# A change to a kernel

A Trainium2 kernel in Tile for eight cores. Each change is traced through the code before it is run; then its result is given, and at the end why.

## The reference

~~~python
import jax, jax.numpy as jnp
from jax import lax
import numpy as np
D_MODEL = 1024
BATCH = 1
SEQ = 512
DEPTH = 2
CHUNK = 128
SGU_GROUPS = 8
SGU_WIDTH = D_MODEL
SGU_GROUP_DIM = SGU_WIDTH // SGU_GROUPS
SB_HEADS = 8
SB_HEAD_DIM = 128
SB_WIDTH = SB_HEADS * SB_HEAD_DIM
Q_BLOCK = 128
D_FF = 4 * D_MODEL
CONV_WIDTH = 3
N_MOD = 6
EPS = 1e-6
IN_COLS = 2 * SGU_WIDTH + 3 * SB_WIDTH + 2 * D_MODEL
kernel_name = "hybrid_sgu_stickbreaking_convffn_trunk"
def _rmsnorm(x, g):
    xf = x.astype(jnp.float32)
    y = xf * lax.rsqrt(jnp.mean(xf * xf, axis=-1, keepdims=True) + EPS)
    return (y * g.astype(jnp.float32)).astype(x.dtype)
def _layernorm(x, g):
    xf = x.astype(jnp.float32)
    mu = jnp.mean(xf, axis=-1, keepdims=True)
    var = jnp.mean(jnp.square(xf - mu), axis=-1, keepdims=True)
    return ((xf - mu) * lax.rsqrt(var + EPS) * g.astype(jnp.float32)).astype(x.dtype)
def _modulate(h, shift, scale):
    return h * (1.0 + scale[:, None, :]) + shift[:, None, :]
def _chunked_sgu(u, v, g_sgu, w_spatial, b_spatial):
    b, s, _ = v.shape
    vn = _layernorm(v, g_sgu)
    vc = vn.reshape(b, s // CHUNK, CHUNK, SGU_GROUPS, SGU_GROUP_DIM)
    causal = jnp.tril(jnp.ones((CHUNK, CHUNK), dtype=bool))
    w_masked = jnp.where(causal[None], w_spatial, 0.0).astype(v.dtype)
    f = jnp.einsum('gts,bcsgd->bctgd', w_masked, vc)
    f = f + jnp.transpose(b_spatial, (1, 0)).astype(v.dtype)[None, None, :, :, None]
    return u * f.reshape(b, s, SGU_WIDTH)
def _stick_breaking_attention(q, k, v):
    b, h, s, dh = q.shape
    nb = s // Q_BLOCK
    scale = SB_HEAD_DIM ** -0.5
    qf = q.astype(jnp.float32) * scale
    kf = k.astype(jnp.float32)
    vf = v.astype(jnp.float32)
    outs = []
    for i in range(nb):
        kv_len = (i + 1) * Q_BLOCK
        qb = qf[:, :, i * Q_BLOCK:kv_len]
        z = jnp.einsum('bhqd,bhkd->bhqk', qb, kf[:, :, :kv_len])
        q_pos = i * Q_BLOCK + jnp.arange(Q_BLOCK)
        mask = jnp.arange(kv_len)[None, :] < q_pos[:, None]
        log_1m_beta = jnp.where(mask, jax.nn.log_sigmoid(-z), 0.0)
        suffix = lax.cumsum(log_1m_beta, axis=3, reverse=True)
        attn = jnp.exp(jnp.where(mask, z + suffix, -jnp.inf))
        outs.append(jnp.einsum('bhqk,bhkd->bhqd', attn, vf[:, :, :kv_len]))
    out = jnp.concatenate(outs, axis=2)
    out = jnp.transpose(out, (0, 2, 1, 3)).reshape(b, s, h * dh)
    return out.astype(v.dtype)
def _token_mixer(h, w_in, g_sgu, w_spatial, b_spatial, w_a_out, w_b_out, w_o):
    b, s, _ = h.shape
    proj = h @ w_in
    split_at = np.cumsum([SGU_WIDTH, SGU_WIDTH, SB_WIDTH, SB_WIDTH, SB_WIDTH, D_MODEL])
    u_a, v_a, q_b, k_b, v_b, gate_a, gate_b = jnp.split(proj, split_at, axis=-1)
    y_a = _chunked_sgu(jax.nn.gelu(u_a, approximate=False), jax.nn.gelu(v_a, approximate=False),
                       g_sgu, w_spatial, b_spatial) @ w_a_out
    to_heads = lambda t: jnp.transpose(t.reshape(b, s, SB_HEADS, SB_HEAD_DIM), (0, 2, 1, 3))
    y_b = _stick_breaking_attention(to_heads(q_b), to_heads(k_b), to_heads(v_b)) @ w_b_out
    merged = jax.nn.sigmoid(gate_a) * y_a + jax.nn.sigmoid(gate_b) * y_b
    return merged @ w_o
def _conv_ffn(h, w_up, conv_w, conv_b, w_down):
    s = h.shape[1]
    up = h @ w_up
    up_p = jnp.pad(up, ((0, 0), (CONV_WIDTH - 1, 0), (0, 0)))
    conv = conv_b[None, None, :]
    for kk in range(CONV_WIDTH):
        conv = conv + conv_w[kk][None, None, :] * up_p[:, kk:kk + s, :]
    a, bval = jnp.split(conv, 2, axis=-1)
    return (jax.nn.gelu(a, approximate=True) * bval) @ w_down
def setup_float32(seed: int = 0) -> dict:
    key = jax.random.key(0)
    ks = jax.random.split(key, 20)
    L, D = DEPTH, D_MODEL
    nrm = lambda k, shape, sc: jax.random.normal(k, shape, jnp.float32) * sc
    return {
        "x": nrm(ks[0], (BATCH, SEQ, D), 1.0),
        "c": nrm(ks[1], (BATCH, D), 1.0),
        "w_ada": nrm(ks[2], (L, D, N_MOD * D), 0.1 * D ** -0.5),
        "b_ada": nrm(ks[3], (L, N_MOD * D), 0.05),
        "g_pre_mix": 1.0 + nrm(ks[4], (L, D), 0.05),
        "g_post_mix": 1.0 + nrm(ks[5], (L, D), 0.05),
        "g_pre_ffn": 1.0 + nrm(ks[6], (L, D), 0.05),
        "g_post_ffn": 1.0 + nrm(ks[7], (L, D), 0.05),
        "w_in": nrm(ks[8], (L, D, IN_COLS), D ** -0.5),
        "g_sgu": 1.0 + nrm(ks[9], (L, SGU_WIDTH), 0.05),
        "w_spatial": nrm(ks[10], (L, SGU_GROUPS, CHUNK, CHUNK), CHUNK ** -0.5),
        "b_spatial": 1.0 + nrm(ks[11], (L, SGU_GROUPS, CHUNK), 0.1),
        "w_a_out": nrm(ks[12], (L, SGU_WIDTH, D), SGU_WIDTH ** -0.5),
        "w_b_out": nrm(ks[13], (L, SB_WIDTH, D), SB_WIDTH ** -0.5),
        "w_o": nrm(ks[14], (L, D, D), D ** -0.5),
        "w_up": nrm(ks[15], (L, D, 2 * D_FF), D ** -0.5),
        "conv_w": nrm(ks[16], (L, CONV_WIDTH, 2 * D_FF), CONV_WIDTH ** -0.5),
        "conv_b": nrm(ks[17], (L, 2 * D_FF), 0.02),
        "w_down": nrm(ks[18], (L, D_FF, D), D_FF ** -0.5),
    }
def reference_float32(x, c, w_ada, b_ada, g_pre_mix, g_post_mix, g_pre_ffn, g_post_ffn,
              w_in, g_sgu, w_spatial, b_spatial, w_a_out, w_b_out, w_o,
              w_up, conv_w, conv_b, w_down):
    c_act = jax.nn.silu(c)
    for l in range(DEPTH):
        mod = c_act @ w_ada[l] + b_ada[l]
        shift_m, scale_m, gate_m, shift_f, scale_f, gate_f = jnp.split(mod, N_MOD, axis=-1)
        h = _modulate(_rmsnorm(x, g_pre_mix[l]), shift_m, scale_m)
        y = _token_mixer(h, w_in[l], g_sgu[l], w_spatial[l], b_spatial[l],
                         w_a_out[l], w_b_out[l], w_o[l])
        x = x + (1.0 + gate_m)[:, None, :] * _rmsnorm(y, g_post_mix[l])
        h = _modulate(_rmsnorm(x, g_pre_ffn[l]), shift_f, scale_f)
        y = _conv_ffn(h, w_up[l], conv_w[l], conv_b[l], w_down[l])
        x = x + (1.0 + gate_f)[:, None, :] * _rmsnorm(y, g_post_ffn[l])
    return x
_drawn_inputs = setup_float32
def setup_float32(seed=0):
    import zlib
    import numpy as np
    out = dict(_drawn_inputs(seed))
    spreads = {}
    factors = {}
    for name, (base, spread) in spreads.items():
        noise = np.random.default_rng([zlib.crc32(name.encode()), seed]).standard_normal(out[name].shape)
        drawn = base * np.exp(spread * noise) if base else spread * noise
        out[name] = __import__('jax').numpy.asarray(drawn.astype(out[name].dtype))
    for name, factor in factors.items():
        out[name] = (out[name] * factor).astype(out[name].dtype)
    return out
def setup_inputs():
    return {k: jnp.asarray(v).astype(jnp.bfloat16) for k, v in setup_float32(0).items()}
def reference(**inputs):
    out = reference_float32(**{k: v.astype(jnp.float32) for k, v in inputs.items()})
    return jax.tree.map(lambda v: v.astype(jnp.bfloat16), out)
~~~

## The kernel

This version passes the check below. Parts that the changes do not touch are left out, as marked.

~~~python
from contextlib import ExitStack
from itertools import zip_longest
import numpy as np
import ml_dtypes
import concourse.bass as bass
from concourse import mybir
C3 = ("core_a", "core_b", "hbm")
AF = mybir.ActivationFunctionType
ALU = mybir.AluOpType
BF = mybir.dt.bfloat16
F32 = mybir.dt.float32
I32 = mybir.dt.int32
EPS = 1e-6
GROUPS = [list(range(8))]
NOSYNC = mybir.DependencyInfo(mybir.DependencyClass.NoSync, mybir.DependencyReason.DATA)
SYNC = mybir.DependencyInfo(mybir.DependencyClass.Sync, mybir.DependencyReason.DATA)
def input_shard_spec():
    return {
        "w_a_out": (None, None, C3),
        "w_b_out": (None, None, C3),
        "w_o": (None, C3, None),
        "w_down": (None, C3, None),
        "w_spatial": (None, C3, None, None),
        "b_spatial": (None, C3, None),
        "g_sgu": (None, C3),
    }
# ... lines 27 to 37 left out
    hi = np.float32(ml_dtypes.bfloat16(EPS))
# ... lines 39 to 43 left out
def kernel(tc, ins, outs):
    nc = tc.nc
    pid = nc.sync.partition_id()
    V, S, P, T = nc.vector, nc.scalar, nc.gpsimd, nc.tensor
# ... lines 48 to 54 left out
    ):
        loads, depth, gate = [], [6], []
        def ld(out, in_):
            d = nc.sync.dma_start(out=out, in_=in_)
            if len(loads) >= depth[0]:
                tc.add_manual_dep(d.ins, loads[-depth[0]].ins.name, SYNC, reason="load depth")
            if gate:
                tc.add_manual_dep(d.ins, gate.pop().ins.name, SYNC, reason="load gate")
            loads.append(d)
            return d
        gathered = {n + str(l): xp.tile([128, 8, nt], F32, name=f"e_{n}{l}")
                    for l in range(2) for n, nt in (("a0", 2), ("a1", 4))}
        hmix, hffn, ufa, ata = ([xp.tile([128, 8, 256], BF, name=f"{n}{h}") for h in range(2)]
                                for n in ("hmix", "hffn", "ufa", "ata"))
        stall = [xp.tile([128, 8, 4], F32, name=f"sta{h}") for h in range(2)]
        rcm = [xp.tile([128, 2, 1024], BF, name=f"rcm{h}") for h in range(2)]
        landing = [*gathered.values(), *hmix, *hffn, *ufa, *ata, *stall, *rcm]
        cc = everything.enter_context(tc.collective(replica_groups=GROUPS, shared_outs=[t[:] for t in landing], sems=38))
        sems = iter(cc.sems)
        def exchange(out, in_, pattern, acquire, a2a=False, sizes=None):
            s = next(sems)
            inc = cc.remote_dma_broadcast_einops(out, in_, remote_sem=s, sizes=sizes, **{"rearrange" if a2a else "repeat": pattern})
            cc.wait_inc(s, inc, acquire=[acquire])
        ctab = nc.inline_tensor(_const_table(), name="ctab")
        cst = wp.tile([128, 128 * 9 + 80], BF, name="cst")
        crow = wp.tile([128, 8], BF, name="crow")
        ld(crow[:], ins["c"][0].rearrange("(p k) -> p k", k=8))
        ada0, ada1 = [None, None], [None, None]
        def load_ada0(l):
            ada0[l] = wp.tile([128, 8, 256], BF, name=f"ada0_{l}", tag="ada0")
            src = ins["w_ada"][l, :, 0:2048].rearrange("(p k) (r c) -> p k r c", k=8, r=8)
            ld(ada0[l][:], src[:, :, bass.ds(pid, 1), :].rearrange("p k r c -> p k (r c)"))
        def load_ada1(l):
            ada1[l] = wp.tile([128, 8, 512], BF, name=f"ada1_{l}", tag="ada1")
            src = ins["w_ada"][l, :, 2048:6144].rearrange("(p k) (r c) -> p k r c", k=8, r=8)
            for k in range(0, 8, 2):
                ld(ada1[l][:, k:k + 2], src[:, k:k + 2, bass.ds(pid, 1), :].rearrange("p k r c -> p k (r c)"))
        load_ada0(0)
        x0 = wp.tile([32, 2, 1024], BF, name="x0")
# ... lines 94 to 100 left out
        rows = wp.tile([64, 128], BF, name="rows")
        rows2 = wp.tile([128, 128], BF, name="rows2")
        cvr = wp.tile([16, 512], BF, name="cvr")
        wsp = wp.tile([128, 2, 128], BF, name="wsp")
        bsp = wp.tile([128, 2, 128], BF, name="bsp")
# ... lines 106 to 109 left out
        kon = wp.tile([128, 2], F32, name="kon")
# ... lines 111 to 114 left out
        win = [wp.tile([128, 8, 7, 128], BF, name=f"win{l}", tag=f"win{l}") for l in range(2)]
        wao = [wp.tile([128, 8, 128], BF, name=f"wao{l}") for l in range(2)]
        wbo = [wp.tile([128, 8, 128], BF, name=f"wbo{l}") for l in range(2)]
        woo = [wp.tile([128, 1024], BF, name=f"woo{l}") for l in range(2)]
        wup = [wp.tile([128, 8, 2, 512], BF, name="wup0"), None]
        wdn = [wp.tile([128, 4, 1024], BF, name=f"wdn{l}") for l in range(2)]
        def load_win(l, pieces):
            v = ins["w_in"][l].rearrange("(k p) (s r c) -> p k s r c", p=128, s=7, r=8)
            for s, k0, k1 in pieces:
                ld(win[l][:, k0:k1, s], v[:, k0:k1, s, bass.ds(pid, 1), :].rearrange("p k r c -> p k (r c)"))
        def load_mix(l):
            for w, nm in ((wao, "w_a_out"), (wbo, "w_b_out")):
                for k in (slice(0, 4), slice(4, 8)):
                    ld(w[l][:, k], ins[nm][l].rearrange("(k p) n -> p k n", p=128)[:, k])
            ld(woo[l][:], ins["w_o"][l])
        def load_ffn(l):
            if l == 1:
                wup[1] = wp.tile([128, 8, 2, 512], BF, name="wup1", tag="win0")
            v = ins["w_up"][l].rearrange("(k p) (s r c) -> p k s r c", p=128, s=2, r=8)
            for k in range(0, 8, 2):
                for s in range(2):
                    ld(wup[l][:, k:k + 2, s], v[:, k:k + 2, s, bass.ds(pid, 1), :].rearrange("p k r c -> p k (r c)"))
        def load_down(l):
            for j in range(4):
                ld(wdn[l][:, j:j + 1], ins["w_down"][l].rearrange("(j p) n -> p j n", p=128)[:, j:j + 1])
        depth[0] = 3
        rT = wp.tile([128, 64], F32, name="rT")
        rT2 = wp.tile([128, 98], F32, name="rT2")
        cvT = wp.tile([128, 16, 4], F32, name="cvT")
        wst = wp.tile([128, 2, 128], BF, name="wst")
        def small_first():
            pr2 = psm.tile([128, 98], F32, name="pr2", tag="ps")
            T.matmul(pr2[:], rows2[0:98, :], cst[0:98, 0:98], start=True, stop=True)
            S.activation(rT2[:], pr2[:], AF.Copy)
            pr = psm.tile([128, 64], F32, name="pr", tag="ps")
            T.matmul(pr[:], rows[:], cst[0:64, 0:64], start=True, stop=True)
            S.activation(rT[:], pr[:], AF.Copy)
        def small_wsp():
            pw = psm.tile([128, 2, 128], F32, name="pw", tag="ps")
            for l in range(2):
                T.matmul(pw[:, l], wsp[:, l], ident, start=True, stop=True)
            V.tensor_tensor(wst[:], pw[:], lower.unsqueeze(1).broadcast_to([128, 2, 128]), ALU.mult)
        def small_conv():
            pc = psm.tile([128, 4, 16], F32, name="pc", tag="ps")
            for j in range(4):
                T.matmul(pc[:, j], cvr[:, j * 128:j * 128 + 128], cst[0:16, 0:16], start=True, stop=True)
            V.tensor_copy(cvT[:], pc[:].rearrange("p j i -> p i j"))
        def gvec(v, l):
            return rT[:, (v * 2 + l) * 8:(v * 2 + l) * 8 + 8]
        def convw(l, kk):
            o = (l * 3 + kk) * 2
            return cvT[:, o:o + 2].rearrange("p s j -> p (s j)")
        def convb(l):
            return cvT[:, 12 + 2 * l:14 + 2 * l].rearrange("p s j -> p (s j)")
        cth = wp.tile([128, 8], F32, name="cth")
        S.activation(cth[:], crow[:], AF.Tanh, scale=0.5)
        csg = wp.tile([128, 8], F32, name="csg")
        V.tensor_scalar(csg[:], cth[:], 0.5, 0.5, ALU.mult, ALU.add)
        cact = wp.tile([128, 8], BF, name="cact")
        V.tensor_tensor(cact[:], csg[:], crow[:], ALU.mult)
        raw, started = {}, []
        def ada_send(l, piece):
            w, nt = (ada0[l], 2) if piece == 0 else (ada1[l], 4)
            name = f"a{piece}{l}"
            ps = psm.tile([128, nt], F32, name="ps_" + name, tag="ps")
# ... lines 180 to 183 left out
            mine = xp.tile([128, nt], F32, name="m_" + name)
# ... lines 185 to 188 left out
        mixA, mixB, mixG, ffnA, ffnB, ffnG = ([None, None] for _ in range(6))
        def scale_of(l, raw, off, v, name, E):
            t1 = wp.tile([128, 8], F32, name=name)
            E.tensor_tensor(t1[:], raw, rT2[:, l * 48 + off:l * 48 + off + 8], ALU.add)
            E.tensor_scalar(t1[:], t1[:], 1.0, None, ALU.add)
            E.tensor_tensor(t1[:], t1[:], gvec(v, l), ALU.mult)
            return t1
        def shift_of(l, raw, off, name, E):
            t1 = wp.tile([128, 8], F32, name=name)
            E.tensor_tensor(t1[:], raw, rT2[:, l * 48 + off:l * 48 + off + 8], ALU.add)
            return t1
        def ada_first(l, E=P):
            e = raw[l, 0]
            mixB[l] = shift_of(l, e[:, 0:8], 0, f"mixB{l}", E)
            mixA[l] = scale_of(l, e[:, 8:16], 8, 0, f"mixA{l}", E)
        def ada_second(l, E=P):
            e = raw[l, 1]
            mixG[l] = scale_of(l, e[:, 0:8], 16, 1, f"mixG{l}", E)
            ffnB[l] = shift_of(l, e[:, 8:16], 24, f"ffnB{l}", E)
            ffnA[l] = scale_of(l, e[:, 16:24], 32, 2, f"ffnA{l}", E)
            ffnG[l] = scale_of(l, e[:, 24:32], 40, 3, f"ffnG{l}", E)
        xT = [wp.tile([128, 8, 2, 16], F32, name=f"xT{h}") for h in range(2)]
# ... lines 211 to 214 left out
        px = [psm.tile([128, 8, 32], F32, name="px", tag="ps") for h in range(2)]
# ... lines 216 to 218 left out
        def rsqrt_ops(v, n, tag):
            y = wk.tile([128, n], F32, name="ry" + tag, tag="ry" + tag)
            a = wk.tile([128, n], F32, name="ra" + tag, tag="ra" + tag)
            q = wk.tile([128, n], F32, name="rq" + tag, tag="rq" + tag)
# ... lines 223 to 231 left out
        def interleave(*lists):
            for ops in zip_longest(*lists):
                for op in ops:
                    if op is not None:
                        op()
        def rsqrt(v, n, tag):
            y, ops = rsqrt_ops(v, n, tag)
            interleave(ops)
            return y
        def square(src):
            sq = wk.tile([128, 8, 32], BF, name="sq", tag="sq")
            S.activation(sq[:].rearrange("p k (c t) -> p k c t", c=2), src, AF.Square)
            return sq
        def mean_sq(sq):
            ps = psm.tile([128, 32], F32, name="pms", tag="ps")
            for k in range(8):
                T.matmul(ps[:], oned, sq[:, k], start=k == 0, stop=False)
            T.matmul(ps[:], epsb, neg1[0:2, 0:32], start=False, stop=True)
            return ps
        def bk(vec):
            return vec[:].unsqueeze(2).broadcast_to([128, 8, 32])
        def bt(r):
            return r[:].unsqueeze(1).broadcast_to([128, 8, 32])
        def flat(t):
            return t[:].rearrange("p k c t -> p k (c t)")
        foldf = wp.tile([128, 128], F32, name="foldf")
        P.tensor_copy(foldf[:], fold)
        hsend = [xp.tile([128, 8, 32], BF, name=f"hs{h}") for h in range(2)]
        stin = [xp.tile([128, 4], F32, name=f"sti{h}") for h in range(2)]
        ufs = [xp.tile([128, 256], BF, name=f"ufs{h}") for h in range(2)]
        ats = [xp.tile([128, 256], BF, name=f"ats{h}") for h in range(2)]
        pts = [xp.tile([128, 2, 1024], BF, name=f"pts{h}") for h in range(2)]
        kT = [wp.tile([128, 512], BF, name=f"kT{l}") for l in range(2)]
        vb = [wp.tile([128, 4, 128], BF, name=f"vb{l}") for l in range(2)]
        halo = [wp.tile([128, 8, 2], F32, name=f"halo{l}") for l in range(2)]
        def section(w, h, out):
            for k in range(8):
                T.matmul(out, w(k), hmix[h][:, k], start=k == 0, stop=k == 7)
        table = ["gelu_and_others"]
        def use_table(name):
            if table[0] != name:
                table[0] = name
                S.preload_act_table_set(name)
        GELU, LNEXP, GELU_T = "gelu_and_others", "natural_log_exp_and_others", "gelu_apprx_tanh_and_others"
        taps = [wp.tile([128, 256], F32, name=f"tap{i}") for i in range(4)]
        for t in taps:
            P.memset(t[:, 0:1], 0.0)
        class Half:
            def __init__(self, l, h):
                self.l, self.h, self.ups, self.cv = l, h, {}, {}
            def ag(self, dst, src, pattern):
                out = dst[:].rearrange("p k (r t) -> p k r t", r=8) if "k" in pattern else dst[:]
                exchange(out, src[:], pattern, dst[:])
            def a2a(self, dst, src):
                exchange(dst[:], src[:], "R (S t) c f -> S (R t) c f", dst[:], a2a=True)
            def N0(self):
                h = self.h
                self.sq = square(px[h][:].rearrange("p k (t c) -> p k c t", c=2))
                r = rsqrt(mean_sq(self.sq), 32, "n")
                self.xa = wk.tile([128, 8, 32], F32, name="xa", tag="xa")
                V.tensor_tensor(self.xa[:].rearrange("p k (c t) -> p k c t", c=2), px[h][:].rearrange("p k (t c) -> p k c t", c=2),
                                r[:].rearrange("p (c t) -> p c t", c=2).unsqueeze(1).broadcast_to([128, 8, 2, 16]), ALU.mult)
            def N01(self):
                S.activation(xT[self.h][:], px[self.h][:].rearrange("p k (t c) -> p k c t", c=2), AF.Copy)
            def N00(self):
                self.times(bk(mixA[0]), mixB[0], hmix)
            def times(self, factor, B, dst):
                h, xa = self.h, self.xa
                V.tensor_tensor(xa[:], xa[:], factor, ALU.mult)
                self.sent = V.tensor_tensor(hsend[h][:].rearrange("p k (t c) -> p k c t", c=2),
                                xa[:].rearrange("p k (c t) -> p k c t", c=2),
                                B[:].unsqueeze(2).unsqueeze(3).broadcast_to([128, 8, 2, 16]), ALU.add)
                self.ag(dst[h], hsend[h], "R p k t -> S p k R t")
            def newton_ops(self):
                self.r, ops = rsqrt_ops(self.ms, 32, "n")
                return ops
            def newton(self):
                interleave(self.newton_ops())
            def N1(self):
                self.ms = mean_sq(self.sq)
            def N2n(self):
                self.newton()
            def N2t(self):
                self.times(bt(self.r), mixB[self.l], hmix)
            def WvP(self):
                self.Wv0()
                self.Wv1()
            def Wv0(self):
                self.pv = []
                self.Wvc(0)
            def Wv1(self):
                self.Wvc(1)
            def Wvc(self, c):
                h, W = self.h, win[self.l]
                pv = psm.tile([128, 2, 128], F32, name="pv", tag="ps")
                for k in range(8):
                    T.matmul(pv[:], hmix[h][:, k, c * 128:c * 128 + 128], W[:, k, 1:5:3], start=k == 0, stop=k == 7)
                self.pv.append(pv)
            def WvE(self):
                l, h = self.l, self.h
                use_table(GELU)
                vg = self.vg = wk.tile([128, 2, 128], F32, name="vg", tag="vg")
                jk = wk.tile([128, 128], BF, name="jk", tag="jk", bufs=1)
                for c in range(2):
                    pv = self.pv[c]
                    S.activation(vg[:, c], pv[:, 0], AF.Gelu, accum_out=stin[h][:, 2 * c:2 * c + 1])
                    V.tensor_copy(vb[l][:, 2 * h + c], pv[:, 1])
                    V.scalar_tensor_tensor(jk[:], vg[:, c], 1.0, vg[:, c], ALU.mult, ALU.mult,
                                           accum_out=stin[h][:, 2 * c + 1:2 * c + 2])
                self.ag(stall[h], stin[h], "R p f -> S p R f")
            def WuP(self):
                W = win[self.l]
                self.pu = psm.tile([128, 256], F32, name="pu", tag="ps")
                section(lambda k: W[:, k, 0], self.h, self.pu[:])
            def WuE(self):
                use_table(GELU)
                ug = self.ug = wk.tile([128, 256], BF, name="ug", tag="ug")
                S.activation(ug[:], self.pu[:], AF.Gelu)
            def WgP(self, g):
                W = win[self.l]
                if g == 0:
                    self.pg = []
                self.pg.append(psm.tile([128, 256], F32, name="pg", tag="ps"))
                section(lambda k: W[:, k, 5 + g], self.h, self.pg[g][:])
            def WgE(self):
                if table[0] != GELU_T:
                    use_table(GELU)
                th = self.th = wk.tile([128, 2, 256], F32, name="th", tag="th")
                for g in range(2):
                    S.activation(th[:, g], self.pg[g][:], AF.Tanh, scale=0.5)
            def Wg0(self):
                self.WgP(0)
            def Wg1(self):
                self.WgP(1)
            def Wv(self):
                self.WvP()
                self.WvE()
            def Wu(self):
                self.WuP()
                self.WuE()
            def Wg(self):
                self.WgP(0)
                self.WgP(1)
                self.WgE()
            def Wq(self):
                W = win[self.l]
                pq = psm.tile([128, 256], F32, name="pq", tag="ps")
                qT = self.qT = wk.tile([128, 256], BF, name="qT", tag="qT")
                section(lambda k: W[:, k, 2], self.h, pq[:])
                S.activation(qT[:], pq[:], AF.Copy, scale=128.0 ** -0.5)
            def Wk(self):
                l, W, h = self.l, win[self.l], self.h
                pk = psm.tile([128, 256], F32, name="pk", tag="ps")
                section(lambda k: W[:, k, 3], h, pk[:])
                S.activation(kT[l][:, 256 * h:256 * h + 256], pk[:], AF.Copy)
            def Wqk(self):
                self.Wq()
                self.Wk()
            def LNa_ops(self):
                h = self.h
                ss = wk.tile([128, 2, 2], F32, name="ss", tag="ss")
                mu = self.mu = wk.tile([128, 2], F32, name="mu", tag="mu")
                m2 = wk.tile([128, 2], F32, name="m2", tag="m2")
                var = wk.tile([128, 2], F32, name="var", tag="var")
                rs = self.rs = wk.tile([128, 2], F32, name="rs", tag="rs")
# ... lines 397 to 404 left out
                ]
            def LNa(self):
                interleave(self.LNa_ops())
            def LNb(self):
                vg, mu, rs = self.vg, self.mu, self.rs
                vn = self.vn = wk.tile([128, 2, 128], BF, name="vn", tag="vn")
                for c in range(2):
                    V.tensor_scalar(vn[:, c], vg[:, c], mu[:, c:c + 1], rs[:, c:c + 1], ALU.subtract, ALU.mult)
            def LNf(self):
                l, h, vn = self.l, self.h, self.vn
                pf = psm.tile([128, 2, 128], F32, name="pf", tag="ps")
                for c in range(2):
                    T.matmul(pf[:, c], vn[:, c], wst[:, l], start=True, stop=True)
                ff = wk.tile([128, 2, 128], BF, name="ff", tag="ff")
                V.scalar_tensor_tensor(ff[:], pf[:], rT2[:, 96 + l:97 + l],
                                       bsp[:, l].unsqueeze(1).broadcast_to([128, 2, 128]), ALU.mult, ALU.add)
                V.tensor_tensor(ufs[h][:], ff[:].rearrange("p a b -> p (a b)"), self.ug[:], ALU.mult)
                self.ag(ufa[h], ufs[h], "R p f -> S p R f")
            def Z1(self):
                l, h = self.l, self.h
                nb = self.nb = 2 * h + 2
                groups = self.groups = [[0, 1]] if h == 0 else [[0, 1], [2, 3]]
                qlo = self.qlo = {j: max(0, (j - 2 * h) * 128) for j in range(nb)}
                slot = self.slot = {}
                for gi, g in enumerate(groups):
                    off = 0
                    for j in g:
                        slot[j] = (gi, off, 256 - qlo[j])
                        off += 256 - qlo[j]
                self.pz, self.spl = {}, {}
                order = list(reversed(list(enumerate(groups))))
                for gi, g in order:
                    n = sum(slot[j][2] for j in g)
                    z = self.pz[gi] = psm.tile([128, n], F32, name=f"z{gi}", tag="ps")
                    for j in g:
                        _, o, w = slot[j]
                        T.matmul(z[:, o:o + w], kT[l][:, j * 128:j * 128 + 128], self.qT[:, qlo[j]:256],
                                 start=j == g[0], stop=False, skip_group_check=True)
                self.order = order
            def Z1m(self):
                self.zc = {}
                for gi, g in self.order:
                    zc = self.zc[gi] = wk.tile([128, sum(self.slot[j][2] for j in g)], F32, name="zc", tag=f"zc{gi}")
                    V.tensor_scalar(zc[:], self.pz[gi][:], 30.0, None, ALU.min)
            def Z1e(self):
                use_table(LNEXP)
                for gi, g in self.order:
                    zc = self.zc[gi]
                    S.activation(zc[:], zc[:], AF.Exp)
                    S.activation(zc[:], zc[:], AF.Ln, bias=1.0)
            def Z1xg(self, i):
                h, slot = self.h, self.slot
                gi, g = self.order[i]
                sp = self.spl[gi] = wk.tile([128, sum(slot[j][2] for j in g)], BF, name="sp", tag=f"sp{gi}")
                V.tensor_tensor(sp[:], self.zc[gi][:], self.pz[gi][:], ALU.max)
                for j in g:
                    if j >= 2 * h:
                        o = slot[j][1]
                        V.tensor_tensor(sp[:, o:o + 128], sp[:, o:o + 128], m01, ALU.mult)
            def Z1x(self):
                for i in range(len(self.order)):
                    self.Z1xg(i)
            def Z1x0(self):
                self.Z1xg(0)
            def Z1x1(self):
                self.Z1xg(1)
            def Z2(self):
                h, nb, slot, qlo, spl = self.h, self.nb, self.slot, self.qlo, self.spl
                use_table(LNEXP)
                self.att = {}
                for gi, g in reversed(list(enumerate(self.groups))):
                    n = sum(slot[j][2] for j in g)
                    z = self.pz[gi]
                    for j in reversed(g):
                        if j >= 2 * h:
# ... lines 480 to 489 left out
                    at = self.att[gi] = wk.tile([128, n], BF, name="at", tag=f"at{gi}")
                    S.activation(at[:], z[:], AF.Exp)
            def Z3(self):
                l, h, nb, slot, qlo = self.l, self.h, self.nb, self.slot, self.qlo
                pav = psm.tile([128, 256], F32, name="pav", tag="ps")
                for j in range(nb):
                    gi, o, w = slot[j]
                    T.matmul(pav[:, qlo[j]:256], vb[l][:, j], self.att[gi][:, o:o + w],
                             start=j == 0, stop=j == nb - 1, skip_group_check=True)
                S.activation(ats[h][:], pav[:], AF.Copy)
                self.ag(ata[h], ats[h], "R p f -> S p R f")
            def Yg(self, g, w, act):
                py = psm.tile([128, 256], F32, name="py", tag="ps")
                for r in range(8):
                    T.matmul(py[:], w[:, r], act[:, r], start=r == 0, stop=r == 7)
                V.scalar_tensor_tensor(self.th[:, g], self.th[:, g], 1.0, py[:], ALU.add, ALU.mult)
            def Y0(self):
                self.Yg(0, wao[self.l], ufa[self.h])
            def Y1(self):
                self.Yg(1, wbo[self.l], ata[self.h])
                mg = self.mg = wk.tile([128, 256], BF, name="mg", tag="mg")
                V.tensor_tensor(mg[:], self.th[:, 0], self.th[:, 1], ALU.add)
            def Y(self):
                self.Y0()
                self.Y1()
            def evac(self, pps, scale, on_act):
                h = self.h
                for i, pp in enumerate(pps):
                    o = pts[h][:, i // 2, (i % 2) * 512:(i % 2) * 512 + 512]
                    if i in on_act:
                        S.activation(o, pp[:], AF.Copy, scale=scale)
                    else:
                        V.tensor_scalar(o, pp[:], scale, None, ALU.mult)
                self.a2a(rcm[h], pts[h])
            def WO(self):
                mgv = self.mg[:].rearrange("p (i c) -> p c i", c=2)
                pps = [psm.tile([128, 512], F32, name="pp", tag="ps") for _ in range(4)]
                for i, pp in enumerate(pps):
                    n = i % 2
                    T.matmul(pp[:], mgv[:, i // 2], woo[self.l][:, n * 512:n * 512 + 512], start=True, stop=True)
                self.evac(pps, 0.5, (0, 2))
            def R0(self, recv, G, late=False):
                yp = psm.tile([128, 8, 2, 16], F32, name="yp", tag="ps")
                for k in range(8):
                    for c in range(2):
                        self.last_sum = T.matmul(yp[:, k, c], recv[:, c, k * 128:k * 128 + 128], s16, start=True, stop=True)
                self.sqy = square(yp[:])
                self.yp, self.G = yp, G
                if not late:
                    self.R0g()
            def R0g(self):
                yg = self.yg = wk.tile([128, 8, 32], F32, name="yg", tag="yg")
                V.tensor_tensor(yg[:], flat(self.yp), bk(self.G), ALU.mult)
            def R1p(self):
                self.ms = mean_sq(self.sqy)
            def R1x(self, out=None):
                h, yg = self.h, self.yg
                V.tensor_tensor(yg[:], yg[:], bt(self.r), ALU.mult)
                x = flat(xT[h])
                if out is None:
                    V.tensor_tensor(x, x, yg[:], ALU.add)
                else:
                    V.tensor_tensor(out[:], x, yg[:], ALU.add)
            def R1s(self, A, to):
                h = self.h
                to.sq = square(xT[h][:])
                to.xa = wk.tile([128, 8, 32], F32, name="xa", tag="xa")
                P.tensor_tensor(to.xa[:], flat(xT[h]), bk(A), ALU.mult)
            def M0(self):
                self.R0(rcm[self.h], mixG[self.l])
            def M0l(self):
                self.R0(rcm[self.h], mixG[self.l], True)
            def M1p(self):
                self.R1p()
            def M1n(self):
                self.newton()
            def M1x(self):
                self.R1x()
            def M1s(self):
                self.R1s(ffnA[self.l], self)
            def M2p(self):
                self.ms = mean_sq(self.sq)
            def M2n(self):
                self.newton()
            def M2t(self):
                self.times(bt(self.r), ffnB[self.l], hffn)
            def corr0(self):
                l = self.l
                corr = self.corr = wk.tile([128, 8, 2], F32, name="corr", tag="corr")
                cw = wk.tile([128, 8], F32, name="cw", tag="cw")
                V.tensor_tensor(corr[:, :, 1], convw(l, 0), halo[l][:, :, 1], ALU.mult)
                V.tensor_tensor(cw[:], convw(l, 1), halo[l][:, :, 1], ALU.mult)
                V.tensor_tensor(corr[:, :, 0], convw(l, 0), halo[l][:, :, 0], ALU.mult)
                V.tensor_tensor(corr[:, :, 0], corr[:, :, 0], cw[:], ALU.add)
            def up(self, j, s):
                l, h = self.l, self.h
                i = s * 4 + j
                pu = psm.tile([128, 256], F32, name="pup", tag="ps")
                for k in range(8):
                    self.last_up = T.matmul(pu[:], wup[l][:, k, s, j * 128:j * 128 + 128], hffn[h][:, k], start=k == 0, stop=k == 7)
                return pu, i, convw(l, 0)[:, i:i + 1], convw(l, 1)[:, i:i + 1], convw(l, 2)[:, i:i + 1], convb(l)[:, i:i + 1]
            def UaP(self, j):
                self.ups[j, 0] = self.up(j, 0)
            def UbP(self, j):
                self.ups[j, 1] = self.up(j, 1)
            def seam(self, i, y, u):
                if self.h == 0:
                    V.tensor_copy(halo[self.l][:, i], u[:, 254:256])
                else:
                    V.tensor_tensor(y[:, 0:2], y[:, 0:2], self.corr[:, i], ALU.add)
            def conv_act(self, j, s):
                u, i, w0, w1, w2, wb = self.ups.pop((j, s))
                y = wk.tile([128, 256], F32, name=f"cy{s}", tag=f"cy{s}")
                S.activation(y[:], u[:], AF.Identity, bias=wb, scale=w2)
                t1 = taps[2 * s + j % 2]
                S.activation(t1[:, 1:256], u[:, 0:255], AF.Copy, scale=w1)
                self.cv[j, s] = u, i, w0, y, t1
            def conv_vec(self, j, s):
                u, i, w0, y, t1 = self.cv.pop((j, s))
                V.scalar_tensor_tensor(y[:, 2:256], u[:, 0:254], w0, y[:, 2:256], ALU.mult, ALU.add)
                self.seam(i, y, u)
                z = y if s == 0 else wk.tile([128, 256], BF, name="cz", tag="cz")
                P.tensor_tensor(z[:], y[:], t1[:], ALU.add)
                return z
            def UaA(self, j):
                use_table(GELU_T)
                if j == 0:
                    self.act = wk.tile([128, 4, 256], BF, name="act", tag="act")
                    if self.h == 1:
                        self.corr0()
                self.conv_act(j, 0)
            def UaV(self, j):
                self.za = self.conv_vec(j, 0)
            def UbA(self, j):
                use_table(GELU_T)
                self.conv_act(j, 1)
            def UbV(self, j):
                self.zb, self.zg, self.j = self.conv_vec(j, 1), self.za, j
            def Ug(self):
                ga = self.ga = wk.tile([128, 256], BF, name="ga", tag="ga")
                S.activation(ga[:], self.zg[:], AF.Gelu_apprx_tanh)
            def Um(self):
                V.tensor_tensor(self.act[:, self.j], self.ga[:], self.zb[:], ALU.mult)
            def down(self, j):
                av = self.act[:].rearrange("p j (i c) -> p j c i", c=2)
                for i, pp in enumerate(self.pps):
                    n = i % 2
                    T.matmul(pp[:], av[:, j, i // 2], wdn[self.l][:, j, n * 512:n * 512 + 512], start=j == 0, stop=j == 3)
            def D0(self):
                self.pps = [psm.tile([128, 512], F32, name="pp", tag="ps") for _ in range(4)]
                for j in range(3):
                    self.down(j)
            def D1(self):
                self.down(3)
                self.evac(self.pps, 1.0, (0, 2))
            def F0(self):
                self.R0(rcm[self.h], ffnG[self.l])
            def F0l(self):
                self.R0(rcm[self.h], ffnG[self.l], True)
            def F1p(self):
                self.R1p()
            def F1n(self):
                self.newton()
            def F1x(self):
                if self.l == 1:
                    self.xo = wk.tile([128, 8, 32], BF, name="xo", tag="xo")
                    self.R1x(self.xo)
                else:
                    self.R1x()
            def F1s(self):
                self.R1s(mixA[1], a2 if self.h == 0 else b2)
            def in_rows(self, src, name, tag):
                hi = wk.tile([128, 8, 32], BF, name="hi", tag="vn")
                lo = wk.tile([128, 8, 32], BF, name="lo", tag="vn")
                split = lambda t: t[:].rearrange("p k (t c) -> p k t c", c=2)
                P.tensor_copy(split(hi), src)
                P.tensor_tensor(split(lo), src, split(hi), ALU.subtract)
                ps = psm.tile([128, 2, 128], F32, name="prow", tag="ps")
                for k in range(8):
                    o = ps[32 * (k // 2):32 * (k // 2) + 32, k % 2]
                    T.matmul(o, hi[:, k], ident, start=True, stop=False, skip_group_check=True)
                    T.matmul(o, lo[:, k], ident, start=False, stop=True, skip_group_check=True)
                rows = wk.tile([128, 256], F32, name=name, tag=tag)
                S.activation(rows[:], ps[:].rearrange("p a b -> p (a b)"), AF.Copy)
                return rows
            def Xr(self):
                self.xrow = self.in_rows(xT[self.h][:].rearrange("p k c t -> p k t c"), "xrow", "xa")
            def Gr(self):
                a2.grow = b2.grow = self.in_rows(ffnG[1][:].unsqueeze(2).unsqueeze(3).broadcast_to([128, 8, 16, 2]), "grow", "vg")
            def G0c(self, c):
                if c == 0:
                    self.yp = psm.tile([128, 256], F32, name="ypr", tag="ps")
                for g in range(4):
                    T.matmul(self.yp[32 * g:32 * g + 32, :], pick[c], rcm[self.h][:, c, g * 256:g * 256 + 256],
                             start=c == 0, stop=c == 1, skip_group_check=True)
            def G0s(self):
                junk = wk.tile([128, 256], BF, name="junk", tag="sq")
                self.ss = wk.tile([128, 1], F32, name="ssr", tag="ssr")
                S.activation(junk[:], self.yp[:], AF.Square, accum_out=self.ss[:])
                self.yg = wk.tile([128, 256], F32, name="ygr", tag="yg")
                V.tensor_tensor(self.yg[:], self.yp[:], self.grow[:], ALU.mult)
            def G0(self):
                self.G0c(0)
                self.G0c(1)
                self.G0s()
            def G1(self):
                ms = self.ms = psm.tile([128, 1], F32, name="msr", tag="ps")
                T.matmul(ms[:], epsb, neg1[0:2, 0:1], start=True, stop=False)
                T.matmul(ms[:], foldf[:], self.ss[:], start=False, stop=True)
            def G2(self):
                h = self.h
                r = rsqrt(self.ms, 1, "r")
                o = hsend[h][:].rearrange("p k t -> p (k t)")
                V.scalar_tensor_tensor(o, self.yg[:], r[:, 0:1], self.xrow[:], ALU.mult, ALU.add)
                v = outs[0][0, 256 * h:256 * h + 256, :].rearrange("(r j) (g f) -> g j r f", r=8, g=4)
                for i in range(0, 128, 64):
                    every = hffn[h][i:i + 64]
                    exchange(every, o[i:i + 64], "R p f -> S p R f", every)
                for g in range(4):
                    (nc.sync if h == 0 or g < 2 else nc.scalar).dma_start(out=v[g], in_=hffn[h][32 * g:32 * g + 32])
            def E0(self):
                h = self.h
                self.down(3)
                for c in range(2):
                    o = pts[h][:, c]
                    S.activation(o[:, 0:512], self.pps[2 * c][:], AF.Copy)
                    V.tensor_copy(o[:, 512:1024], self.pps[2 * c + 1][:])
                    exchange(rcm[h][:, c], o, "R (S t) f -> S (R t) f", rcm[h][:, c], a2a=True)
        a, b = Half(0, 0), Half(0, 1)
        a2, b2 = Half(1, 0), Half(1, 1)
        def step(half, name):
            if name[0] == "U" and name[-1].isdigit():
                for part in (name[2:-1] or "PE").replace("E", "AV"):
                    getattr(half, name[:2] + part)(int(name[-1]))
            else:
                getattr(half, name)()
        def run(steps, la, lb):
            for st in steps.split():
                if "+" in st:
                    halves = {"a": la, "b": lb, "A": a2, "B": b2}
                    interleave(*(getattr(halves[part[0]], {"F1n": "newton", "M1n": "newton", "M2n": "newton", "N2n": "newton"}.get(
                        part[2:], part[2:]) + "_ops")() for part in st.split("+")))
                    continue
                who, name = st.split(".")
                if who in "ab":
                    step(la if who == "a" else lb, name)
                elif who in "AB":
                    step(a2 if who == "A" else b2, name)
                else:
                    extra[name]()
# ... lines 740 to 752 left out
        def loads2():
            gate.append(b2.sent)
            load_down(1)
        def loads1():
            depth[0] = 2
            gate.append(b.last_sum)
            load_ada0(1)
            load_ada1(1)
            load_win(1, [(s, k, k + 4) for s in (1, 4, 0, 5, 6, 2, 3) for k in (0, 4)])
            load_mix(1)
        def warm(n=5):
            t = psm.tile([128, 512], F32, name="warm", tag="ps")
            for _ in range(n):
                T.matmul(t[:], ident, cst[:, 0:512], start=True, stop=True)
        extra = {
            "small": small_first,
            "ada0f": lambda: ada_first(0, V),
            "wsp": small_wsp,
            "gelu": lambda: use_table(GELU),
            "nle": lambda: use_table(LNEXP),
            "apx": lambda: use_table(GELU_T),
            "ada0s": lambda: ada_send(0, 1),
            "ada0d": lambda: ada_second(0),
            "conv": small_conv,
            "loads0": loads0,
            "loads1": loads1,
            "loads2": loads2,
            "warm": warm,
            "warm6": lambda: warm(6),
            "ffn1": lambda: load_ffn(1),
            "ada1s": lambda: (ada_send(1, 0), ada_send(1, 1)),
            "ada1d0": lambda: ada_first(1),
            "ada1d1": lambda: ada_second(1),
        }
        up_m = ("a.Ua0 a.UbP0 a.UaP1 a.UbE0 a.UaA1 b.M0l a.UbP1 a.Ug b.M1p x.loads1 x.ffn1 a.UaV1 a.Um b.R0g a.UbA1 a.UaP2 b.M1n a.UbP2 a.UbV1 a.UaA2 a.Ug b.M1x b.M1s a.UaV2 a.Um "
                "a.UbA2 b.M2p a.UaP3 a.UbV2 b.M2n a.UbP3 a.UaA3 a.Ug b.M2t a.UaV3 a.Um a.UbE3 a.Ug a.D0 a.Um a.D1 ")
        run("a.N0 x.small x.warm6 a.N01 b.N01 x.ada0f a.N00 x.loads0 b.N0 b.N00 x.wsp x.warm a.Wv a.Wu a.LNa a.Wq b.Wv0 a.Wk b.Wv1 b.WvE a.LNb a.LNf x.nle a.Z1 a.Z1m a.Z1e a.Z1x b.LNa b.WuP a.Wg0 a.Z2 a.Wg1 a.Z3 x.gelu a.WgE b.WuE b.LNb a.Y0 b.LNf b.Wq x.nle b.Wk a.Y1 b.Z1 x.ada0s a.WO "
            "b.Z1m b.Z1e b.Wg0 x.ada0d b.Wg1 b.Z1x0 a.M0l a.M1p b.Z1x1 b.Z2 a.M1n a.R0g a.M1x a.M1s b.Z3 x.apx b.WgE a.M2p a.M2n a.M2t b.Y0 x.conv x.warm b.Y1 b.WO "
            + up_m +
            "x.ada1s x.ada1d0 b.Ua0 b.UbP0 b.UaP1 b.UbE0 b.UaA1 a.F0l b.UbP1 b.Ug a.F1p b.UaV1 b.Um a.R0g b.UbA1 b.UaP2 a.F1n b.UbP2 b.UbV1 b.UaA2 b.Ug a.F1x a.F1s b.UaV2 b.Um "
            "b.UbA2 A.N1 b.UaP3 b.UbV2 A.N2n b.UbP3 b.UaA3 b.Ug A.N2t b.UaV3 b.Um b.UbE3 b.Ug b.D0 b.Um x.gelu b.D1", a, b)
        run("A.Wv A.Wu b.F0 b.F1p x.nle A.Wq A.Wk b.F1n+A.LNa A.Z1 b.F1x b.F1s A.Z1m B.N1 A.Wg0 A.Z1e A.LNb B.N2n B.N2t x.loads2 A.Z1x A.LNf A.Wg1 x.warm A.Z2 A.Z3 x.gelu A.WgE x.ada1d1 "
            "B.Wv0 B.Wv1 B.WvE B.WuP B.WuE A.Y0 A.Y1 x.nle B.Wq A.WO B.LNa B.Wk B.LNb B.Z1 B.Z1m B.Z1e A.M0l B.Z1x0 B.Z1x1 A.M1p A.R0g A.M1n B.Z2 B.Wg0 A.M1x A.M1s B.LNf B.Z3 B.Wg1 x.apx B.WgE A.M2p A.M2n A.M2t B.Y0 x.warm B.Y1 B.WO "
            + up_m.replace("a.", "A.").replace("b.", "B.").replace("x.loads1 x.ffn1 ", "A.Gr ").replace("A.D1 ", "A.D1 A.Xr B.Xr ") +
            "B.Ua0 B.UbP0 B.UaP1 B.UbE0 B.UaA1 B.UbP1 B.Ug A.G0 B.UaV1 B.Um B.UbA1 A.G1 B.UaP2 A.G2 B.UbP2 B.UbV1 B.UaA2 B.Ug B.UaV2 B.Um "
            "B.UbA2 B.UaP3 B.UbV2 B.UbP3 B.UaA3 B.Ug B.UaV3 B.Um B.UbE3 B.Ug B.D0 B.Um B.E0 B.G0 B.G1 B.G2", a, b)
~~~

## The check

Each version is built for the chip and then run in the instruction-level simulator with its race detector on. The run must end, and the outputs must be finite and agree with the reference within bounds. A version can fail by a data race, a semaphore race, a deadlock, NaN or inf, wrong values, a read of memory that it has not written, or a refusal by the build. The simulator fills memory that was never written with NaN and refuses most reads of bytes that still belong to an earlier tile. Tile gives a tile its slot at its first write; tiles of one tag take their slots in the order in which the code first writes them, while other ready work may be reordered; a deadlock over slots is found when the kernel is built.

## Change 1, to the kernel above

~~~diff
--- before.py
+++ after.py
@@ -446,12 +446,18 @@
                 for gi, g in self.order:
                     zc = self.zc[gi] = wk.tile([128, sum(self.slot[j][2] for j in g)], F32, name="zc", tag=f"zc{gi}")
                     V.tensor_scalar(zc[:], self.pz[gi][:], 30.0, None, ALU.min)
+            def Z1eg(self, i):
+                use_table(LNEXP)
+                zc = self.zc[self.order[i][0]]
+                S.activation(zc[:], zc[:], AF.Exp)
+                S.activation(zc[:], zc[:], AF.Ln, bias=1.0)
             def Z1e(self):
-                use_table(LNEXP)
-                for gi, g in self.order:
-                    zc = self.zc[gi]
-                    S.activation(zc[:], zc[:], AF.Exp)
-                    S.activation(zc[:], zc[:], AF.Ln, bias=1.0)
+                for i in range(len(self.order)):
+                    self.Z1eg(i)
+            def Z1e0(self):
+                self.Z1eg(0)
+            def Z1e1(self):
+                self.Z1eg(1)
             def Z1xg(self, i):
                 h, slot = self.h, self.slot
                 gi, g = self.order[i]
@@ -592,24 +598,31 @@
                 self.ups[j, 0] = self.up(j, 0)
             def UbP(self, j):
                 self.ups[j, 1] = self.up(j, 1)
-            def seam(self, i, y, u):
-                if self.h == 0:
-                    V.tensor_copy(halo[self.l][:, i], u[:, 254:256])
-                else:
-                    V.tensor_tensor(y[:, 0:2], y[:, 0:2], self.corr[:, i], ALU.add)
             def conv_act(self, j, s):
                 u, i, w0, w1, w2, wb = self.ups.pop((j, s))
                 y = wk.tile([128, 256], F32, name=f"cy{s}", tag=f"cy{s}")
                 S.activation(y[:], u[:], AF.Identity, bias=wb, scale=w2)
-                t1 = taps[2 * s + j % 2]
-                S.activation(t1[:, 1:256], u[:, 0:255], AF.Copy, scale=w1)
-                self.cv[j, s] = u, i, w0, y, t1
+                t1 = None
+                if s == 0 or j < 2:
+                    t1 = taps[2 * s + j % 2]
+                    S.activation(t1[:, 1:256], u[:, 0:255], AF.Copy, scale=w1)
+                self.cv[j, s] = u, i, w0, w1, y, t1
             def conv_vec(self, j, s):
-                u, i, w0, y, t1 = self.cv.pop((j, s))
-                V.scalar_tensor_tensor(y[:, 2:256], u[:, 0:254], w0, y[:, 2:256], ALU.mult, ALU.add)
-                self.seam(i, y, u)
+                u, i, w0, w1, y, t1 = self.cv.pop((j, s))
                 z = y if s == 0 else wk.tile([128, 256], BF, name="cz", tag="cz")
-                P.tensor_tensor(z[:], y[:], t1[:], ALU.add)
+                o = y
+                if t1 is None:
+                    V.scalar_tensor_tensor(y[:, 1:256], u[:, 0:255], w1, y[:, 1:256], ALU.mult, ALU.add)
+                    o = z
+                V.scalar_tensor_tensor(o[:, 2:256], u[:, 0:254], w0, y[:, 2:256], ALU.mult, ALU.add)
+                if self.h == 0:
+                    V.tensor_copy(halo[self.l][:, i], u[:, 254:256])
+                    if o is not y:
+                        V.tensor_copy(o[:, 0:2], y[:, 0:2])
+                else:
+                    V.tensor_tensor(o[:, 0:2], y[:, 0:2], self.corr[:, i], ALU.add)
+                if t1 is not None:
+                    P.tensor_tensor(z[:], y[:], t1[:], ALU.add)
                 return z
             def UaA(self, j):
                 use_table(GELU_T)
@@ -658,12 +671,15 @@
                     self.R1x()
             def F1s(self):
                 self.R1s(mixA[1], a2 if self.h == 0 else b2)
-            def in_rows(self, src, name, tag):
-                hi = wk.tile([128, 8, 32], BF, name="hi", tag="vn")
-                lo = wk.tile([128, 8, 32], BF, name="lo", tag="vn")
-                split = lambda t: t[:].rearrange("p k (t c) -> p k t c", c=2)
-                P.tensor_copy(split(hi), src)
-                P.tensor_tensor(split(lo), src, split(hi), ALU.subtract)
+            def split(self, src, tag):
+                hi = wk.tile([128, 8, 32], BF, name="hi", tag=tag)
+                lo = wk.tile([128, 8, 32], BF, name="lo", tag=tag)
+                v = lambda t: t[:].rearrange("p k (t c) -> p k t c", c=2)
+                P.tensor_copy(v(hi), src)
+                P.tensor_tensor(v(lo), src, v(hi), ALU.subtract)
+                self.parts = hi, lo
+            def in_rows(self, name, tag):
+                hi, lo = self.parts
                 ps = psm.tile([128, 2, 128], F32, name="prow", tag="ps")
                 for k in range(8):
                     o = ps[32 * (k // 2):32 * (k // 2) + 32, k % 2]
@@ -672,10 +688,14 @@
                 rows = wk.tile([128, 256], F32, name=name, tag=tag)
                 S.activation(rows[:], ps[:].rearrange("p a b -> p (a b)"), AF.Copy)
                 return rows
-            def Xr(self):
-                self.xrow = self.in_rows(xT[self.h][:].rearrange("p k c t -> p k t c"), "xrow", "xa")
-            def Gr(self):
-                a2.grow = b2.grow = self.in_rows(ffnG[1][:].unsqueeze(2).unsqueeze(3).broadcast_to([128, 8, 16, 2]), "grow", "vg")
+            def Xh(self):
+                self.split(xT[self.h][:].rearrange("p k c t -> p k t c"), ("mg", "vn")[self.h])
+            def Xp(self):
+                self.xrow = self.in_rows("xrow", "th")
+            def Grh(self):
+                self.split(ffnG[1][:].unsqueeze(2).unsqueeze(3).broadcast_to([128, 8, 16, 2]), "vn")
+            def Grp(self):
+                a2.grow = b2.grow = self.in_rows("grow", "vg")
             def G0c(self, c):
                 if c == 0:
                     self.yp = psm.tile([128, 256], F32, name="ypr", tag="ps")
@@ -792,7 +812,7 @@
             "x.ada1s x.ada1d0 b.Ua0 b.UbP0 b.UaP1 b.UbE0 b.UaA1 a.F0l b.UbP1 b.Ug a.F1p b.UaV1 b.Um a.R0g b.UbA1 b.UaP2 a.F1n b.UbP2 b.UbV1 b.UaA2 b.Ug a.F1x a.F1s b.UaV2 b.Um "
             "b.UbA2 A.N1 b.UaP3 b.UbV2 A.N2n b.UbP3 b.UaA3 b.Ug A.N2t b.UaV3 b.Um b.UbE3 b.Ug b.D0 b.Um x.gelu b.D1", a, b)
         run("A.Wv A.Wu b.F0 b.F1p x.nle A.Wq A.Wk b.F1n+A.LNa A.Z1 b.F1x b.F1s A.Z1m B.N1 A.Wg0 A.Z1e A.LNb B.N2n B.N2t x.loads2 A.Z1x A.LNf A.Wg1 x.warm A.Z2 A.Z3 x.gelu A.WgE x.ada1d1 "
-            "B.Wv0 B.Wv1 B.WvE B.WuP B.WuE A.Y0 A.Y1 x.nle B.Wq A.WO B.LNa B.Wk B.LNb B.Z1 B.Z1m B.Z1e A.M0l B.Z1x0 B.Z1x1 A.M1p A.R0g A.M1n B.Z2 B.Wg0 A.M1x A.M1s B.LNf B.Z3 B.Wg1 x.apx B.WgE A.M2p A.M2n A.M2t B.Y0 x.warm B.Y1 B.WO "
-            + up_m.replace("a.", "A.").replace("b.", "B.").replace("x.loads1 x.ffn1 ", "A.Gr ").replace("A.D1 ", "A.D1 A.Xr B.Xr ") +
+            "B.Wv0 B.Wv1 B.WvE B.WuP B.WuE A.Y0 A.Y1 x.nle B.Wq B.LNa A.WO B.LNb B.Wk B.LNf B.Z1 B.Z1m B.Z1e0 A.M0l B.Z1x0 B.Z1e1 A.M1p A.R0g A.M1n A.M1x B.Z1x1 A.M1s A.Grh A.Xh B.Z2 B.Wg0 B.Z3 B.Wg1 x.apx B.WgE A.M2p A.M2n A.M2t A.Grp A.Xp B.Y0 x.warm B.Y1 B.WO "
+            + up_m.replace("a.", "A.").replace("b.", "B.").replace("x.loads1 x.ffn1 ", "").replace("B.M1s ", "B.M1s B.Xh ").replace("A.D0 ", "A.D0 B.Xp ") +
             "B.Ua0 B.UbP0 B.UaP1 B.UbE0 B.UaA1 B.UbP1 B.Ug A.G0 B.UaV1 B.Um B.UbA1 A.G1 B.UaP2 A.G2 B.UbP2 B.UbV1 B.UaA2 B.Ug B.UaV2 B.Um "
             "B.UbA2 B.UaP3 B.UbV2 B.UbP3 B.UaA3 B.Ug B.UaV3 B.Um B.UbE3 B.Ug B.D0 B.Um B.E0 B.G0 B.G1 B.G2", a, b)
~~~

### Trace

1. The hunks, in order.
   - `Z1e` is cut into `Z1eg(i)`, `Z1e0` and `Z1e1`. It touches the zc0 and zc1 tiles and the ScalarE table choice.
   - `seam` is folded into `conv_vec`. For s == 1, j >= 2 the tap tile and the Pool add are dropped, and VectorE makes the w1 term and writes `cz`.
   - `in_rows` is cut into `split`, which stores `self.parts`, and `in_rows`, which reads it. `Xr` and `Gr` become `Xh`, `Xp`, `Grh`, `Grp`. Tags: hi and lo in "mg" (A.Xh) or "vn" (B.Xh, Grh), xrow in "th", grow in "vg".
   - The layer-2 schedule is reordered: `B.LNa`, `B.LNb` and `B.LNf` come earlier, the `Z1e` parts are spread, and `A.Grh A.Xh` come before `B.Z2`. `A.Grp A.Xp` come before `B.Y0`, `B.Xh` after `B.M1s`, and `B.Xp` after `A.D0`.

2. `Z1eg`. For h == 1, `order` is [(1,[2,3]), (0,[0,1])]. `B.Z1e0` treats group 1 and `B.Z1x0` reads its zc. `B.Z1e1` treats group 0 and `B.Z1x1` reads it later. `zc = self.zc[self.order[i][0]]` picks the key rightly. For h == 0, `A.Z1e` loops once. Does a name such as `Z1e0` fall into the "U" branch of `step`? No: `name[0] == "U"` fails and `getattr` finds the method. `A.M0l` between the two parts uses Square on ScalarE without changing `table`. The Trainium skill's ScalarE page says cheap functions sit in every set, and a pass loads the set an activation needs, so this affects cost only.

3. `conv_vec`, trip j = 0, s = 1. `t1 = taps[2]`, `o = y`; cols 2..255 get w0, cols 0..1 get corr or stay, and Pool adds t1 into `cz`. This is the earlier computation.
   Trip j = 2, s = 1. `t1` is None, and `y[:, 1:256]` gains w1*u[0:255]. Then `o[:, 2:256]`, with o = z, gets w0*u[0:254] + y[2:256].
   Are columns 0 and 1 of z written? With h == 0, `V.tensor_copy(o[:, 0:2], y[:, 0:2])` does it. With h == 1, the add of `self.corr[:, i]` does. Column 0 is w2*u0 + bias, with halo terms where h == 1, and column 1 also has w1*u0. All 256 columns of z are covered.
   Trip j = 3 is the same. For s == 0, t1 is always set.

4. Operand rules there. The VectorE operands are u (PSUM), y (SBUF) and a [128,1] scalar. The Trainium skill's PSUM page allows one PSUM tensor input per VectorE instruction, which holds. The bf16 output goes to SBUF. The 5-tuple became a 6-tuple at both the store `self.cv[j, s] = u, i, w0, w1, y, t1` and the pop, so unpacking matches. The in-place y update uses identical in and out ranges. Every access is to a Tile tile, so its ordering is generated.

5. Moved `B.LNa`, `B.LNb`, `B.LNf`. LNa needs `stall[1]`, exchanged in `B.WvE`, which is earlier. (LNa_ops is partly left out.) LNf needs `self.ug` from `B.WuE`, earlier in the same string. Its exchange draws `next(sems)` the same number of times and every core runs one program. `ufa[1]` is next read at `B.Y0`, which is later.

6. Tag "vn". Order: A.vn, B.vn, Grh hi, Grh lo, B.Xh hi, B.Xh lo. The pool's bufs line is left out; the passing code kept hi and lo of one tag alive together, so at least two slots serve "vn". A.vn's last reader is `A.LNf`. B.vn's is `B.LNf`, now ahead of `A.Grh`. B.Xh comes after the Grh pair's last use. No circular wait with two slots.

7. Tag "mg". A.mg is read by `A.WO`, before `A.Xh`. Assuming the pool default gives "mg" the same count as "vn", hi and lo fit. They are read by `A.Xp` (and any other user of `parts`), before B.mg's write in `B.Y1`. Both shapes are 256 bf16 per partition, so the slot size stays.

8. Tags "th" and "vg". A.th ends with `A.Y1`; B.th is first written at `B.WgE`; A.xrow follows at `A.Xp` in A.th's old slot. B.xrow follows at `B.Xp`, after `A.D0`, with B.th ended at `B.Y1`. No later "th" tile exists. grow in "vg" comes after both vg tiles, whose last readers are the two LNb steps. xrow is 256 F32 against th's 512, so no growth.

9. PSUM. `prow` tiles now appear before `B.Y0` and after `A.D0`. Each is freed by one ScalarE copy, which needs its matmuls and a slot for the `rows` tile it writes (step 8). While the second waits for a slot, older tiles such as the pup tiles have readers earlier in the code. The four `pps` stay live alongside it, but it does not depend on `A.D1`. No cycle is visible.

10. Data seen by `Xh`. `A.Xh` follows `A.M1x`, which updates `xT[0]` last, and `B.Xh` follows `B.M1s`, after `B.M1x`. `ffnG[1]` is made by `x.ada1d1`, earlier. The sources of the splits are the right values.

11. Does the matmul pair read the split that was made for it? `split` ends with `self.parts = hi, lo`, one attribute per Half. In the string, `A.Grh A.Xh` run back to back, both on `a2`:
    - `A.Grh`: a2.parts = (hi, lo) of `ffnG[1]`, in "vn".
    - `A.Xh`: a2.parts = (hi, lo) of `xT[0]`, in "mg". The first pair is now unreferenced.
    - `A.Grp`: `hi, lo = self.parts` gives the xT[0] pair, so `grow` becomes the rows of x.
    - `A.Xp`: the same pair, so `xrow` is right.
    - `B.Xh`, `B.Xp` use b2.parts, which nothing overwrites.
    Does anything between restore the gain? The steps between `A.Xh` and `A.Grp` are Z2, Wg0, Z3, Wg1, apx, WgE, M2p, M2n, M2t; none assigns `parts`. So `a2.grow = b2.grow` holds x of half 0 for both halves.

12. Effect. `G0s` computes `self.yg = self.yp * self.grow`, and `G2` adds `xrow` after the multiply by r. The reference needs (1 + gate_f) * g_post_ffn, near 1 per channel. Here the factor is the residual activation of half 0, with magnitude of order one or more and either sign. Every output's FFN term is therefore scaled by an unrelated finite number. The bytes were written, in live tiles, so there is no NaN, stale read or race. The unread Grh pair is written and released, needing no consumer.

13. Weighing. Steps 2 to 10 close without a race or slot cycle, given the pool depth inferred in steps 6 and 7. Step 11 is certain on every schedule, because the mix-up is in Python object binding when the kernel is traced. The forecast is a clean build and run with finite outputs that differ widely from the reference over the whole tensor.

Verdict before the run: it gives wrong values (chance of passing: 2 in 100).

### Result

The version gave wrong values.

~~~text
AssertionError: relative error 9.981282e-01 > 2e-2
assert 0.9981282465478772 < 0.02
~~~

## Trying a fix

Step 11 finds it: `A.Xh` rebinds `a2.parts` before `A.Grp` reads it, so `grow` holds x. The relative error 9.981282e-01 against the bound 2e-2 is the result of `G0s` multiplying by it. Gain and residual pairs need separate names; the printed order can stay.

~~~diff
--- before.py
+++ after.py
@@ -678,7 +678,7 @@
                 P.tensor_copy(v(hi), src)
                 P.tensor_tensor(v(lo), src, v(hi), ALU.subtract)
-                self.parts = hi, lo
-            def in_rows(self, name, tag):
-                hi, lo = self.parts
+                return hi, lo
+            def in_rows(self, parts, name, tag):
+                hi, lo = parts
                 ps = psm.tile([128, 2, 128], F32, name="prow", tag="ps")
                 for k in range(8):
@@ -690,11 +690,11 @@
                 return rows
             def Xh(self):
-                self.split(xT[self.h][:].rearrange("p k c t -> p k t c"), ("mg", "vn")[self.h])
+                self.xparts = self.split(xT[self.h][:].rearrange("p k c t -> p k t c"), ("mg", "vn")[self.h])
             def Xp(self):
-                self.xrow = self.in_rows("xrow", "th")
+                self.xrow = self.in_rows(self.xparts, "xrow", "th")
             def Grh(self):
-                self.split(ffnG[1][:].unsqueeze(2).unsqueeze(3).broadcast_to([128, 8, 16, 2]), "vn")
+                self.gparts = self.split(ffnG[1][:].unsqueeze(2).unsqueeze(3).broadcast_to([128, 8, 16, 2]), "vn")
             def Grp(self):
-                a2.grow = b2.grow = self.in_rows("grow", "vg")
+                a2.grow = b2.grow = self.in_rows(self.gparts, "grow", "vg")
             def G0c(self, c):
                 if c == 0:
~~~

`A.Grp` now reads the pair of `ffnG[1]` and both `Xp` steps read their own x pair. No tile, byte or exchange is added. The gain pair now holds two "vn" slots until `A.Grp`, but `B.LNf` precedes it and `B.Xh` follows, so no slot cycle appears. The remaining risk is a second fault hidden by the wrong values, in the new convolution path or the left-out pool sizes; it looks small. Chance of passing: 93 in 100.

The patched version passed the check.

The pass confirms that the mixed-up pair was the only fault this check could see, with the inferred slots of "vn", "mg" and "th" sufficient; the patched version was not run on a chip. It cures the fault by giving each pair its own name, adds no ordering and keeps the whole change. Running `Grh` and `Grp` on `b2`, whose `B.Xh` comes after `B.Grp`, would be another place to mend.

## Why change 1 failed

The deciding rule comes from the code: a Python attribute holds its last assignment when the kernel is traced. Before the change, `in_rows` made hi and lo as local names and used them in the same call, so no other step could replace them. The wrong operand is in the program itself, so a chip would compute the same wrong values (not run).

The trace in hindsight. The forecast was right. Step 11 decided it, and step 12 carried it to `G0s`. The counts hold: columns 0 to 255 of `cz` are all written in step 3, xrow is 256 F32 against 512 for `th`, and hi or lo has 256 bf16 per partition as `mg` has. Steps 6 to 8 rested on an inferred number of slots, since the pool lines are left out, and step 5 on `LNa_ops`, partly left out. The patched version keeps the tags, the order and the `conv_vec` rewrite and changes only the names that hold the pairs, so its pass settles those doubts for the check. Step 11 was the only fault named, and the patched version does not have it.

To carry over. When one helper is split into a producing step and a consuming step that pass tiles through an object attribute, list the schedule's calls per object and attribute, and check that no other producer assigns that attribute between a producer and the last consumer of its tiles. As far as this mix-up goes, producers that assign different attributes, as in the patched version, may run in either order; their slots and data still need a check.
